# A change to a kernel

A Trainium2 kernel in raw Bass. Each change is traced through the code before it is run; then its result is given, and at the end why.

## The inputs

From the reference program:

~~~python
D_MODEL = 1024
BATCH = 1
SEQ = 256
DEPTH = 2
N_HEADS = 16
QK_NOPE_DIM = 64
QK_ROPE_DIM = 32
QK_DIM = QK_NOPE_DIM + QK_ROPE_DIM
V_HEAD_DIM = 64
Q_LORA_RANK = 384
KV_LORA_RANK = 256
ROPE_THETA = 10000.0
Q_BLOCK = 128
HYENA_WIDTH = 1024
HYENA_ORDER = 2
SHORT_CONV_WIDTH = 3
FILTER_EMB_DIM = 33
FILTER_HIDDEN = 64
DECAY_TARGET = 1e-2
FAST_DECAY_PCT = 0.3
SLOW_DECAY_PCT = 1.5
N_EXPERTS = 16
EC_CAPACITY_FACTOR = 2
EXPERT_FF = 1408
N_BRANCHES = 2
RMS_EPS = 1e-6
COL_Q = 0
COL_KV = COL_Q + Q_LORA_RANK
COL_KROPE = COL_KV + KV_LORA_RANK
COL_HYENA = COL_KROPE + QK_ROPE_DIM
COL_GATE = COL_HYENA + (HYENA_ORDER + 1) * HYENA_WIDTH
IN_COLS = COL_GATE + N_BRANCHES * D_MODEL
kernel_name = "hybrid_mla_hyena_ec_moe_encoder"
~~~

The reference program's inputs, by name, type and shape:

~~~text
x: float32 [1, 256, 1024]
norm1_w: float32 [2, 1024]
w_in: float32 [2, 1024, 5792]
q_a_norm_w: float32 [2, 384]
w_q_b: float32 [2, 384, 1536]
kv_a_norm_w: float32 [2, 256]
w_kv_b: float32 [2, 256, 2048]
q_norm_w: float32 [2, 96]
k_norm_w: float32 [2, 96]
short_conv_w: float32 [2, 3, 3072]
short_conv_b: float32 [2, 3072]
filt_w1: float32 [2, 33, 64]
filt_b1: float32 [2, 64]
filt_freq1: float32 [2, 64]
filt_w2: float32 [2, 64, 64]
filt_b2: float32 [2, 64]
filt_freq2: float32 [2, 64]
filt_w3: float32 [2, 64, 2048]
filt_skip: float32 [2, 2, 1024]
w_attn_branch: float32 [2, 1024, 1024]
w_hyena_branch: float32 [2, 1024, 1024]
w_out: float32 [2, 1024, 1024]
norm2_w: float32 [2, 1024]
router_w: float32 [2, 1024, 16]
expert_w_gate: float32 [2, 16, 1024, 1408]
expert_w_up: float32 [2, 16, 1024, 1408]
expert_w_down: float32 [2, 16, 1408, 1024]
~~~

## The kernel

This version passes the check below. Parts that the changes do not touch are left out, as marked.

~~~python
from contextlib import ExitStack
import concourse.bass as bass
from concourse import mybir
F32 = mybir.dt.float32
ALU = mybir.AluOpType
ACT = mybir.ActivationFunctionType
AX = mybir.AxisListType
ds = bass.ds
P = 128
D, S, DEPTH = 1024, 256, 2
SB, DB = S // P, D // P
NH, NOPE, ROPE, VD = 16, 64, 32, 64
# ... lines 13 to 91 left out
EP = 32
W_N = DB + DB * EP
def build(nc, x, vecs, fvecs, qkw_in, consts_in, decay_in, w_lat, w_q_b, units_in,
          filt12, filt3, filt3_next, w_ga, w_gbu, w_down, w_down_last, out):
    with ExitStack() as ctx:
# ... lines 97 to 114 left out
        ps_t = ctx.enter_context(nc.psum_tensor("ps", [P, 8, 512], F32))
        def bank(b, n=512, off=0, rows=P, row0=0):
            return ps_t[row0:row0 + rows, b, off:off + n]
# ... lines 118 to 222 left out
        wout_psum xmid_dve n2_dve norm2_rms xn2_act xn2T_psum xn2T_dve xn2T_act lgT_psum lgT_dve lg_psum lmax_dve lexp_act
# ... lines 224 to 234 left out
        def _(sp):
            for L in range(DEPTH):
# ... lines 237 to 335 left out
                sp.wait_ge(s["lgT_psum"], (L + 1) * SB)
# ... lines 337 to 407 left out
        def _(pe):
            mm = nc.tensor.matmul
# ... lines 410 to 414 left out
            def unread(count):
                for _ in range(count):
                    mm(bank(7, S), late[:, 0:P], late[:, 0:S], start=True, stop=True)
            def filter_hidden(L, k):
                if k == 0:
                    pe.wait_ge(s["dft_in"], 16)
                    pe.wait_ge(s["filt_in"], 16 * (L + 1))
                    mm(bank(7, S), w12[L][0:33, 0:P], cst[0:33, C_FEAT:C_FEAT + S],
                       start=True, stop=True).then_inc(s["filt_psum"], 1)
                else:
                    pe.wait_ge(s["consts_in"], 16)
                    pe.wait_ge(s["sin_act"], 2 * L + 1)
                    mm(bank(7, S), w12[L][:, 64:64 + P], h1T[L], start=True, stop=True).then_inc(s["filt_psum"], 1)
            def filter_time(L, it):
# ... lines 429 to 434 left out
                for t in range(SB):
# ... lines 436 to 441 left out
                    m = mm(bank(t), h, w, start=True, stop=True)
# ... lines 443 to 446 left out
            def filter_spectrum(L, it, f, bank0):
# ... lines 448 to 450 left out
                for par in range(2):
                    m = mm(bank(bank0 + par, rows=NK), basis(par, f), hflt[L][it % 2][:, par], start=True, stop=True)
                m.then_inc(s["dft_psum"], 1)
            def filter_sum(L, it, b, off):
# ... lines 455 to 457 left out
                for j in range(4):
                    m = mm(bank(b, 1, off + j), habs[L][:, j * P:(j + 1) * P], ones, start=True, stop=True)
# ... lines 460 to 484 left out
            for L in range(DEPTH):
# ... lines 486 to 499 left out
                for t in range(SB):
                    for i in range(DB):
# ... lines 502 to 505 left out
                        mm(bank(4 + 2 * t, QR + ROPE), xw[:, i, t * P:(t + 1) * P], m1[:, i, 0:QR + ROPE],
                           start=i == 0, stop=i == DB - 1)
                    for i in range(DB):
                        m = mm(bank(5 + 2 * t, KVR), xw[:, i, t * P:(t + 1) * P], m1[:, i, QR + ROPE:LAT],
                               start=i == 0, stop=i == DB - 1)
                    if t == 0:
                        pe.wait_ge(s["r_dve"], L + 1)
                        for tt_ in range(SB):
                            m = mm(bank(2, P, tt_ * P), n1[:, tt_:tt_ + 1].to_broadcast([P, P]), ident, start=True, stop=True)
# ... lines 515 to 529 left out
                def half_block(b, k):
                    n, j = 1 + b // 4, b % 4
                    for i in range(4 * k, 4 * k + 4):
                        m = mm(bank(b % 2, S), unit8(L, n)[:, i, j * P:(j + 1) * P], xnT[:, i],
# ... lines 534 to 549 left out
                for g in range(6):
# ... lines 551 to 553 left out
                    for i in range(QB):
                        m = mm(bank((3 + g) % 7), latT[:, i, t * P:(t + 1) * P], m2[L][:, i, c * 512:(c + 1) * 512],
# ... lines 556 to 561 left out
                for g in range(8):
# ... lines 563 to 567 left out
                    for i in range(KVB):
                        m = mm(bank((3 + g % 6) % 7), latT[:, QB + i, t * P:(t + 1) * P], wkv[:, i, c * 512:(c + 1) * 512],
# ... lines 570 to 581 left out
                def gate_product(i, g, dst):
                    for k in range(DB):
                        m = mm(dst, unit8(L, 7 + 2 * (i // 4) + g)[:, k, i % 4 * P:(i % 4 + 1) * P], xnT[:, k],
# ... lines 585 to 593 left out
                def scores(G):
# ... lines 595 to 597 left out
                    for t in range(SB):
                        for hd in range(HEADS):
                            k = slice(NOPE * (hd % 2), NOPE * (hd % 2 + 1))
                            mm(bank(3 + hd, S, t * S), qkT[k, hd // 2, t * P:(t + 1) * P], qkT[k, hd // 2, S:2 * S],
                               start=t == 0, stop=False)
                    for t in range(SB):
                        for hd in range(HEADS):
                            k = slice(ROPE * hd, ROPE * (hd + 1))
                            m = mm(bank(3 + hd, S, t * S), qkT[k, 2, t * P:(t + 1) * P], qkT[k, 2, S:2 * S],
# ... lines 607 to 614 left out
                def values(G, pair):
# ... lines 616 to 619 left out
                    for kb in range(SB):
                        for hd in range(2):
                            m = mm(bank(7, S, rows=VD, row0=VD * hd), v_t[:, kb, (2 * g + hd) * VD:(2 * g + hd + 1) * VD],
# ... lines 623 to 668 left out
                def to_spectrum(it):
# ... lines 670 to 676 left out
                    for f in range(2):
                        for par in range(2):
                            m = mm(bank(2 * f + par, rows=NK), basis(par, f), z_t[:, c, par], start=True, stop=True)
                        m.then_inc(s["zf_psum"], 1)
                def from_spectrum(it):
# ... lines 682 to 684 left out
                    for j in range(4):
                        for par in range(2):
                            for f in range(2):
                                a = C_IF + (2 * par + f) * P
                                m = mm(bank(5 + j // 2, P, (j % 2) * S + par * P), yf[:, 2 * par + f, j * P:(j + 1) * P],
                                       cst[0:NK, a:a + P], start=f == 0, stop=f == 1)
                        if j % 2:
                            m.then_inc(s["y_psum"], 1)
                def branch(i, g):
                    c, j = i // 4, i % 4
                    n = 11 + 2 * c + g
                    if j == 0:
                        unit_arrived(L, n)
                    if i < 2 and g == 0:
                        pe.wait_ge(s["b_dve"], (L + 1) * 8)
                    elif i < 2:
                        pe.wait_ge(s["post_dve"], (L + 1) * 4 + FREE)
                    elif g == 0:
                        pe.wait_ge(s["merged_dve"], L * 8 + i - 1)
                    for k in range(DB):
                        m = mm(bank(2 * (i % 2) + 1, S, g * S), unit8(L, n)[:, k, j * P:(j + 1) * P],
                               (uT if g else aT)[:, k], start=k == 0, stop=k == DB - 1)
                    if g == 1:
                        m.then_inc(s["branch_psum"], 1)
                def own_filter(it):
                    if it < 3:
                        filter_time(0, it + 1)
                    for f in range(2):
                        filter_spectrum(0, it, f, 3 + 2 * f)
                    if it == 0:
                        pe.wait_ge(s["sig_act"], 1)
                    filter_sum(0, it, 2, 0)
                if L == 0:
                    filter_time(0, 0)
                    next_gates()
                    for it in range(3):
                        own_filter(it)
                    z_transposed(0)
                    for f in range(2):
                        filter_spectrum(0, 3, f, 3 + 2 * f)
                    z_transposed(1)
                    filter_sum(0, 3, 2, 0)
                else:
                    z_transposed(0)
                    next_gates()
                    z_transposed(1)
                next_gates()
                to_spectrum(0)
                next_gates()
                next_gates()
                to_spectrum(1)
                next_gates()
                from_spectrum(0)
                next_gates()
                z_transposed(2)
                next_gates()
                to_spectrum(2)
                next_gates()
                from_spectrum(1)
                next_gates()
                z_transposed(3)
                next_gates()
                to_spectrum(3)
                next_gates()
                from_spectrum(2)
                next_gates()
                branch(0, 0)
                next_gates()
                next_gates()
                from_spectrum(3)
                branch(1, 0)
                branch(0, 1)
                branch(1, 1)
                for i in range(2, DB):
                    branch(i, 0)
                    branch(i, 1)
                def w_out(t, c, k0, k1):
                    if t == 0 and k0 == 0:
                        unit_arrived(L, 15 + c)
                    for k in range(k0, k1):
                        if t == 0 and c == 0 and k == DB - 1:
                            pe.wait_ge(s["merged_dve"], (L + 1) * 8)
                        m = mm(bank(4 + 2 * t + c), mT[:, k, t * P:(t + 1) * P], unit8(L, 15 + c)[:, k],
                               start=k == 0, stop=k == DB - 1)
                    if k1 == DB:
                        m.then_inc(s["wout_psum"], 1)
                def x_transposed(t, c):
                    pe.wait_ge(s["xmid_dve"], L * 4 + 2 * t + c + 1)
                    for b in (2 * c, 2 * c + 1):
# ... lines 774 to 788 stand in the diff
                       start=True, stop=True).then_inc(s["lg_psum"], 1)
                pe.wait_ge(s["merged_dve"], L * 8 + 7)
                pe.wait_ge(s["consts_in"], 16)
                w_out(0, 0, 0, DB)
                w_out(0, 1, 0, DB)
                w_out(1, 0, 0, DB)
# ... lines 795 to 808 stand in the diff
                    return mm(bank(4 + k), ident, x3[:, t, c * HW:(c + 1) * HW], start=True, stop=False)
                held(0)
                pe.wait_ge(s["aff_dve"], (L + 1) * SB)
                for t in range(SB):
                    m = tp(bank(0, P, t * P, rows=E), aff[:, t], ident)
                m.then_inc(s["affT_psum"], 1)
                pe.wait_ge(s["consts_in"], 16)
                for k in range(1, 4):
                    m = held(k)
                m.then_inc(s["x_held_psum"], 1)
                pe.wait_ge(s["left_dve"], L + 1)
                for t in range(SB):
                    m = tp(bank(1, E, t * E), work[:, t * P:(t + 1) * P], ident[0:E, 0:E])
                m.then_inc(s["leftT_psum"], 1)
                pe.wait_ge(s["dft_in"], 16)
                pe.wait_ge(s["picked_dve"], L + 1)
                tri = cst[:, C_TRI:C_TRI + P]
                mm(bank(0, SB * E, S), tri, picked, start=True, stop=False)
                mm(bank(0, E, S + E), ones.to_broadcast([P, P]), picked[:, 0:E], start=False,
                   stop=True).then_inc(s["rank_psum"], 1)
                def group(g, last):
                    pe.wait_ge(s["pick_dve"], L * NG + g + 1)
                    pe.wait_ge(s["xn2_act"], (L + 1) * SB)
                    pe.wait_ge(s["o_act"], L * E + g * GROUP + FREE)
                    pe.wait_ge(s["o_dve"], L * E + g * GROUP + FREE)
                    def picked_rows(b):
                        if b >= 2:
                            pe.wait_ge(s["xs_dve"], 4 * (L * NG + g) + b - 1 + FREE)
                        for i in (2 * b, 2 * b + 1):
                            for t in range(SB):
                                m = mm(bank(b % 2, P, (i % 2) * P), xn2[:, t, i * P:(i + 1) * P], pick[:, t],
                                       start=t == 0, stop=t == SB - 1)
                        m.then_inc(s["xs_psum"], 1)
                    picked_rows(0)
                    picked_rows(1)
                    if g:
                        picked_rows(2)
                        picked_rows(3)
                    for q in range(GROUP):
                        e = g * GROUP + q
                        n = L * E + e
                        def product(b, w, i):
                            for j in range(CT):
                                row, c0 = w[i], j * FT
                                if b == 3 and e == 1 and i >= DB - 2 and (i == DB - 1 or j >= 2):
                                    row, c0 = xt, (i - 1) * FF - HELD_AT + j * FT
                                elif b == 3 and e == 1 and i == DB - 3 and j < 3 and L == DEPTH - 1:
                                    row, c0 = cst, C_F + j * FT
                                m = mm(bank(b, QW[j], rows=CAP, row0=CAP * j), xs[:, i, q * CAP:(q + 1) * CAP],
                                       row[:, c0:c0 + QW[j]], start=i == 0, stop=i == DB - 1)
                            return m
                        home = int(second_home(L, e))
                        if home == 0:
                            pe.wait_ge(wga_in[0], L * 8 * E + 8 * e + 32)
                        elif L < DEPTH - 1 and e >= E - 2:
                            pe.wait_ge(wga_in[1], 8 * E + 16 * (e - E) + 96)
                        else:
                            pe.wait_ge(wga_in[1], L * (8 * E + 80) + 8 * (e - 1) + 80)
                        ahead = FILTER_STEPS[q]
                        if q == 2:
                            pe.wait_ge(s["wga_third_in"], 48 * (L + 1))
                        if L == DEPTH - 1 and last and q == GROUP - 1:
                            pe.wait_ge(s["wga_last_in"], 16)
                        pe.wait_ge(s["sil_act"], n + FREE)
                        for i in range(DB):
                            if e == 0 and i == 4:
                                picked_rows(2)
                                picked_rows(3)
                            if q == 0 and i % 2 == 0:
                                pe.wait_ge(s["xs_dve"], 4 * (L * NG + g) + i // 2 + 1 + FREE)
                            m = product(2, wg[home], i)
                            if e == 0 and i in (0, 3, 5):
                                m.then_inc(s["gate_rows"], 1)
                        m.then_inc(s["gate_done"], 1)
                        if last and L < DEPTH - 1 and ahead[0] is not None:
                            filter_ahead(L + 1, ahead[0], n)
                        pe.wait_ge(s["hid_dve"], n + FREE)
                        product(3, wu[home], 0).then_inc(s["gate_a"], 1)
                        pe.wait_ge(s["wgbu_in"], 16 * (L * E + 1 + e))
                        for i in range(1, DB):
# ... lines 889 to 922 left out
                        for b in range(FB):
                            for c in range(2):
                                for j in range(len(TILES[b])):
                                    m = mm(bank(c, rows=CAP, row0=CAP * j),
# ... lines 927 to 940 left out
                def to_tokens(n, k, t, c):
                    if n - L * E < HELD:
                        mm(bank(4 + k), gselT[:, t * P:(t + 1) * P], o_sb[:, c * 512:(c + 1) * 512],
# ... lines 944 to 946 left out
                    mm(bank(6 + k % 2), gselT[:, t * P:(t + 1) * P], o_sb[:, c * 512:(c + 1) * 512],
                       start=True, stop=True).then_inc(s["y2_psum"], 1)
                def last_output(n):
                    def tiles(c, r0, r1):
                        for r in range(r0, r1):
                            b, j = r // CT, r % CT
                            m = mm(bank(5 - c % 2, QC, rows=CAP, row0=CAP * j), hT[:, b * P + CAP * j:b * P + CAP * (j + 1)],
# ... lines 954 to 956 left out
                    def quarter_to_tokens(c):
                        pe.wait_ge(s["x_dve"], n * 4 + max(c - 1, 0) + X_FREE)
                        for t in range(SB):
                            m = mm(bank(6 + c % 2, QC, t * QC), gselT[:, t * P:(t + 1) * P], o_sb[:, c * QC:(c + 1) * QC],
# ... lines 961 to 996 left out
        def _(act):
# ... lines 998 to 1011 left out
            for L in range(DEPTH):
# ... lines 1013 to 1056 left out
                def odd_filter(M, it, banks):
                    n, c = it // 2, it % 2
                    for f in range(2):
                        act.wait_ge(s["dft_psum"], M * 8 + 2 * it + f + 1)
                        af(spec[M][0:NK, n, 2 + f, c * HW:(c + 1) * HW], bank(banks[f] + 1, rows=NK),
# ... lines 1062 to 1141 left out
                def odd_z(it):
                    if it >= 1:
                        act.wait_ge(s["prod_dve"], L * 4 + it)
                    for f in range(2):
                        act.wait_ge(s["zf_psum"], L * 8 + 2 * it + f + 1)
                        af(ab[:, 2 + f], bank(2 * f + 1, rows=NK), ACT.Copy).then_inc(s["odd_act"], 1)
# ... lines 1148 to 1180 left out
                def scaled_copies(t, b):
                    act.wait_ge(s["xn2T_psum"], L * 8 + 4 * t + b + 1)
                    for i in (2 * b, 2 * b + 1):
                        m = af(aT[:, i, t * P:(t + 1) * P], bank(b, P, (i % 2) * S + t * P), ACT.Copy,
                               scale=fvec[:, W_N2 + i:W_N2 + i + 1])
                    m.then_inc(s["xn2T_act"], 1)
# ... lines 1187 to 1195 left out
                scaled_copies(0, 1)
                scaled_copies(0, 3)
# ... lines 1198 to 1200 left out
                scaled_copies(1, 1)
                squares(1, 1)
                root(1)
                scaled_copies(1, 3)
# ... lines 1205 to 1217 left out
                def expert(e, last, ahead=(), held=False):
# ... lines 1219 to 1222 left out
                    af(sil[0:ROWS_LAST, 2 * P:FT], bank(2, P, 2 * P, rows=ROWS_LAST),
# ... lines 1224 to 1261 left out
        def _(dve):
# ... lines 1263 to 1273 left out
            def sine_argument(L, k):
# ... lines 1275 to 1277 left out
                ts(a, bank(7, S, rows=64), vec[0:64, c:c + 1], vec[0:64, c + 1:c + 2], ALU.add, ALU.mult)
# ... lines 1279 to 1300 left out
            def filter_parts(L, it, banks, sums):
                n, c = it // 2, it % 2
                cs = slice(c * HW, (c + 1) * HW)
                for f in range(2):
                    dve.wait_ge(s["hodd_act"], L * 8 + 2 * it + f + 1)
                    even, odd = bank(banks[f], rows=NK), spec[L][0:NK, n, 2 + f, cs]
# ... lines 1307 to 1337 left out
            for L in range(DEPTH):
# ... lines 1339 to 1485 left out
                def sums(it):
                    dve.drain()
                    for f in range(2):
                        dve.wait_ge(s["odd_act"], L * 8 + 2 * it + f + 1)
                        even, odd = bank(2 * f, rows=NK), ab[:, 2 + f]
# ... lines 1491 to 1503 left out
                    tt(terms_f[0], terms_f[0], terms_f[1], ALU.subtract)
                    dve.drain()
                    tt(terms_f[1], ab_f[0], ab_f[1], ALU.add).then_inc(s["prod_dve"], 1)
                def spectrum(it):
                    dve.drain()
                    if it >= 1:
                        dve.wait_ge(s["y_psum"], L * 8 + 2 * it)
                    for par, op in enumerate((ALU.add, ALU.subtract)):
                        m = tt(yf[:, 2 * par:2 * par + 2], terms[:, 0:2], terms[:, 2:4], op)
                    m.then_inc(s["yf_dve"], 1)
                def gate_z(it):
                    n, c = it // 2, it % 2
                    for jj in range(2):
                        dve.wait_ge(s["y_psum"], L * 8 + 2 * it + jj + 1)
                        b0 = 4 * c + 2 * jj
                        for r in range(2):
                            k = n * DB + b0 + r
                            in_time = uT[:, b0 + r].rearrange("p (m two) -> p m two", two=2)
                            stt(in_time, in_time, hskip[:, k:k + 1],
                                bank(5 + jj, S, r * S).rearrange("p (two m) -> p m two", two=2), ALU.mult, ALU.add)
                        dve.drain()
                        for r in range(2):
                            k = n * DB + b0 + r
                            m = stt(uT[:, b0 + r], uT[:, b0 + r], hinv[:, k:k + 1], uT[:, 8 * (n + 1) + b0 + r],
                                    ALU.mult, ALU.mult)
                    m.then_inc(s["post_dve"], 1)
                sums(0)
                products(0)
                spectrum(0)
                sums(1)
                gate_z(0)
                products(1)
                spectrum(1)
                sums(2)
                gate_z(1)
                products(2)
                spectrum(2)
                sums(3)
                products(3)
                gate_z(2)
                spectrum(3)
                gate_z(3)
                for i in range(DB):
                    dve.wait_ge(s["sig_act"], L * 8 + i + 1)
                    dve.wait_ge(s["branch_psum"], L * 8 + i + 1)
                    gm = gm_t[:, i % 2]
                    tt(gm, sg[i], bank(2 * (i % 2) + 1), ALU.mult)
                    dve.drain()
                    tt(mT[:, i], gm[:, 0:S], gm[:, S:2 * S], ALU.add).then_inc(s["merged_dve"], 1)
                def x_mid(k):
                    t, c = k // 2, k % 2
                    dve.wait_ge(s["wout_psum"], L * 4 + k + 1)
                    xc = x3[:, t, c * 512:(c + 1) * 512]
                    tt(xc, xc, bank(4 + k), ALU.add).then_inc(s["xmid_dve"], 1)
                def scaled_copies(t, b):
                    dve.wait_ge(s["xn2T_psum"], L * 8 + 4 * t + b + 1)
                    for i in (2 * b, 2 * b + 1):
                        m = ts(aT[:, i, t * P:(t + 1) * P], bank(b, P, (i % 2) * S + t * P),
                               fvec[:, W_N2 + i:W_N2 + i + 1], None, ALU.mult)
                    m.then_inc(s["xn2T_dve"], 1)
                def logits_by_k(t):
                    dve.wait_ge(s["lgT_psum"], L * SB + t + 1)
                    copy(lgT[:, t * P:(t + 1) * P], bank(4, P, t * P)).then_inc(s["lgT_dve"], 1)
                def inverse_norm(t):
                    dve.wait_ge(s["norm2_rms"], L * SB + t + 1)
                    recip(n2[:, t:t + 1], n2[:, 2 + t:3 + t]).then_inc(s["n2_dve"], 1)
                def largest(t):
                    dve.wait_ge(s["lg_psum"], L * SB + t + 1)
                    reduce(lmax[:, t:t + 1], bank(5 + t, E, t * E), AX.X, ALU.max, negate=True)
                    dve.drain()
                    tt(lmax[:, t:t + 1], lmax[:, t:t + 1], n2[:, t:t + 1], ALU.mult).then_inc(s["lmax_dve"], 1)
                def affinities(t):
                    dve.wait_ge(s["lexp_act"], L * SB + t + 1)
                    recip(lmax[:, 2 + t:3 + t], lmax[:, 2 + t:3 + t])
                    dve.drain()
                    ts(aff[:, t], aff[:, t], lmax[:, 2 + t:3 + t], None, ALU.mult).then_inc(s["aff_dve"], 1)
                dve.wait_ge(s["fvec_in"], 16 * (L + 1))
                x_mid(0)
                x_mid(1)
                x_mid(2)
# ... lines 1584 to 1594 stand in the diff
                affinities(0)
                affinities(1)
                dve.wait_ge(s["affT_psum"], L + 1)
                left = bank(0, S, rows=E)
                for _ in range(CAP // 8):
                    nc.vector.max(top8, left)
                    dve.drain()
                    m = nc.vector.match_replace(work, top8, left, -1.0)
                    dve.drain()
                    left = work
                m.then_inc(s["left_dve"], 1)
                dve.wait_ge(s["leftT_psum"], L + 1)
                ts(picked, bank(1, SB * E), 0.0, None, ALU.is_lt).then_inc(s["picked_dve"], 1)
                dve.wait_ge(s["rank_psum"], L + 1)
                dve.drain()
                tt(pos_flat, picked, bank(0, SB * E, S), ALU.mult)
                dve.drain()
                def group(g, last, first=False):
                    for t in range(SB):
                        m = tt(pick[:, t].rearrange("p (q c) -> p q c", q=GROUP),
                               cst[:, C_IOTA:C_IOTA + P].rearrange("p (q c) -> p q c", q=GROUP),
                               pos[:, t, ds(g * GROUP, GROUP)].unsqueeze(2).to_broadcast([P, GROUP, CAP]),
                               ALU.is_equal)
                    m.then_inc(s["pick_dve"], 1)
                    for b in range(4):
                        dve.wait_ge(s["xs_psum"], 4 * (L * NG + g) + b + 1)
                        tt(xs[:, 2 * b:2 * b + 2], bank(b % 2, S).rearrange("p (i c) -> p i c", i=2),
                               fvec[:, W_N2 + 2 * b:W_N2 + 2 * b + 2].unsqueeze(2).to_broadcast([P, 2, P]),
                               ALU.mult).then_inc(s["xs_dve"], 1)
                    for q in range(GROUP):
                        e = g * GROUP + q
                        n = L * E + e
                        for t in range(SB):
                            m = ts(gsel[:, t], cst[:, C_IOTA:C_IOTA + P], pos[:, t, ds(e, 1)],
                                   aff[:, t, ds(e, 1)], ALU.is_equal, ALU.mult)
                        m.then_inc(s["gsel_dve"], 1)
                        if last and L < DEPTH - 1 and FILTER_STEPS[q][0] is not None:
                            filter_ahead(L + 1, FILTER_STEPS[q][0])
                        dve.wait_ge(s["sil_act"], n + 1 + FREE)
                        dve.wait_ge(s["up_done"], n + 1 + FREE)
                        tt(hid_e[:, 0:2 * P], sil[:, 0:2 * P], bank(3, 2 * P), ALU.mult)
                        tt(hid_e[0:ROWS_LAST, 2 * P:FT], sil[0:ROWS_LAST, 2 * P:FT],
                           bank(3, P, 2 * P, rows=ROWS_LAST), ALU.mult).then_inc(s["hid_dve"], 1)
                        dve.wait_ge(s["hT_psum"], n + 1)
                        held = first and q < HELD
                        copy(hT[:, 0:2 * P + ROWS_LAST], bank(1 if held else 5, 2 * P + ROWS_LAST)).then_inc(s["hT_dve"], 1)
                        if last and L < DEPTH - 1:
                            filter_ahead(L + 1, FILTER_STEPS[q][1])
                        if last and q == GROUP - 1:
                            last_output(n)
                            return
                        dve.wait_ge(s["o_psum"], n + 1 + FREE)
                        copy(o_sb[:, 512:1024], bank(1)).then_inc(s["o_dve"], 1)
                        for k in range(4):
                            t, c = k // 2, k % 2
                            if held and q < HELD - 1:
                                continue
                            dve.wait_ge(s["y2_psum"], n * 4 + k + 1)
                            xc = x3[:, t, c * 512:(c + 1) * 512]
                            if held:
                                copy(xc, bank(4 + k)).then_inc(s["x_dve"], HELD)
                            else:
                                tt(xc, xc, bank(6 + k % 2), ALU.add).then_inc(s["x_dve"], 1)
                def last_output(n):
                    def added(c):
                        dve.wait_ge(s["y2_psum"], n * 4 + c + 1)
                        xc = x3[:, :, c * QC:(c + 1) * QC]
                        tt(xc, xc, bank(6 + c % 2).rearrange("p (t c) -> p t c", t=SB), ALU.add).then_inc(s["x_dve"], 1)
                    dve.wait_ge(s["o_quarter_psum"], L * 3 + 2)
                    copy(o_sb[:, QC:2 * QC], bank(4, QC)).then_inc(s["o_second_dve"], 1)
                    added(0)
                    dve.wait_ge(s["o_quarter_psum"], L * 3 + 3)
                    copy(o_sb[:, 2 * QC:3 * QC], bank(5, QC)).then_inc(s["o_dve"], 1)
                    for c in range(1, 4):
                        added(c)
                group(0, False, True)
                with dve.Fori(1, NG - 1) as g:
                    group(g, False)
                group(NG - 1, True)
def constants():
# ... lines 1675 to 1703 left out
    c[:, C_SUM:C_SUM + E] = np.arange(P)[:, None] % EP == np.arange(E)[None]
# ... lines 1705 to 1710 left out
def kernel(**inputs):
# ... lines 1712 to 1728 left out
    router = np.pad(k_major(a["router_w"]), ((0, 0), (0, 0), (0, 0), (0, EP - E)))
# ... lines 1730 to 1739 left out
    def half(w, c0):
        return w[..., c0:c0 + HW].reshape(DEPTH, P, UNIT)
    w_a, w_h, w_o = k_major(a["w_attn_branch"]), k_major(a["w_hyena_branch"]), k_major(a["w_out"])
    for c in range(2):
        units += [half(w_in, hy0 + p * D + c * HW) for p in range(3)]
    for c in range(2):
        units += [half(w_in, gate0 + c * HW), half(w_in, gate0 + D + c * HW)]
    for c in range(2):
        units += [half(w_a, c * HW), half(w_h, c * HW)]
    units += [half(w_o, 0), half(w_o, HW)]
# ... lines 1750 to 1774 left out
~~~

## The check

Each version is built for the chip and then run in the instruction-level simulator with its race detector on. The run must end, and the outputs must be finite and agree with the reference within bounds. A version can fail by a data race, a semaphore race, a deadlock, NaN or inf, wrong values, a read of memory that it has not written, or a refusal by the build. The simulator fills memory that was never written with NaN and refuses most reads of bytes that still belong to an earlier tile.

## Change 1, to the kernel above

~~~diff
--- before.py
+++ after.py
@@ -774,15 +774,16 @@
                         for i in (2 * b, 2 * b + 1):
                             m = tp(bank(b, P, i % 2 * S + t * P), x3[:, t, i * P:(i + 1) * P], ident)
                         m.then_inc(s["xn2T_psum"], 1)
-                def logits_by_k(t):
-                    for i in range(DB):
-                        if i % 4 == 0:
-                            pe.wait_ge(s["xn2T_dve"], 4 * L + 2 * t + 1 + i // 4)
-                            pe.wait_ge(s["xn2T_act"], 4 * L + 2 * t + 1 + i // 4)
-                        m = mm(bank(4, P, t * P, rows=EP, row0=EP * (i % 4)),
+                def logits_half(t, half):
+                    pe.wait_ge(s["xn2T_dve"], 4 * L + 2 * t + 1 + half)
+                    pe.wait_ge(s["xn2T_act"], 4 * L + 2 * t + 1 + half)
+                    for n in range(4):
+                        i = n + 4 * half
+                        m = mm(bank(4, P, t * P, rows=EP, row0=EP * n),
                                fvec[:, W_RT + i * EP:W_RT + (i + 1) * EP], aT[:, i, t * P:(t + 1) * P],
-                               start=i < 4, stop=i >= 4)
-                    m.then_inc(s["lgT_psum"], 1)
+                               start=half == 0, stop=half == 1)
+                    if half:
+                        m.then_inc(s["lgT_psum"], 1)
                 def logits(t):
                     pe.wait_ge(s["lgT_dve"], 2 * L + t + 1)
                     mm(bank(5 + t, E, t * E), lgT[:, t * P:(t + 1) * P], cst[:, C_SUM:C_SUM + E],
@@ -795,14 +796,15 @@
                 x_transposed(0, 0)
                 x_transposed(0, 1)
                 w_out(1, 1, 0, 3)
+                x_transposed(1, 0)
+                w_out(1, 1, 3, DB)
                 pe.wait_ge(s["fvec_in"], 16 * (L + 1))
-                logits_by_k(0)
-                x_transposed(1, 0)
-                w_out(1, 1, 3, 6)
+                logits_half(0, 0)
+                logits_half(0, 1)
+                x_transposed(1, 1)
+                logits_half(1, 0)
                 logits(0)
-                w_out(1, 1, 6, DB)
-                x_transposed(1, 1)
-                logits_by_k(1)
+                logits_half(1, 1)
                 logits(1)
                 def held(k):
                     t, c = k // 2, k % 2
@@ -1584,11 +1586,11 @@
                 scaled_copies(0, 0)
                 scaled_copies(0, 2)
                 inverse_norm(0)
+                scaled_copies(1, 0)
+                x_mid(3)
                 logits_by_k(0)
-                scaled_copies(1, 0)
+                scaled_copies(1, 2)
                 largest(0)
-                x_mid(3)
-                scaled_copies(1, 2)
                 inverse_norm(1)
                 logits_by_k(1)
                 largest(1)
~~~

### Trace

1. The diff, hunk by hunk.
- PE helper: `logits_by_k(t)` becomes `logits_half(t, half)`. It touches bank 4 at columns t*P, row quadrants EP*n, and the semaphores xn2T_dve, xn2T_act and lgT_psum.
- PE order: `x_transposed(1, 0)` (banks 0, 1) and the whole rest of `w_out(1, 1)` (bank 7) move ahead of the logits. `x_transposed(1, 1)` (banks 2, 3) and `logits_half(1, 0)` (bank 4) move ahead of `logits(0)` (bank 5).
- DVE order: `scaled_copies(1, 0)` (bank 0) and `x_mid(3)` (bank 7) move ahead of `logits_by_k(0)` (reads bank 4). `scaled_copies(1, 2)` (bank 2) moves ahead of `largest(0)` (bank 5).

2. Does the helper compute the same thing? For half=0, n=0..3 gives i=0..3, rows 0, 32, 64, 96, start=True, stop=False. For half=1, i=4..7 falls on the same rows with start=False, stop=True. The old loop had `row0=EP * (i % 4)`, `start=i < 4`, which is the same set. Each group has its own 32-partition quadrant. By the Trainium skill's PSUM page, first_mm clears bits over the bank for the quadrants written, so the four groups do not disturb each other. The increment of lgT_psum comes once per t, when `half` is 1. The arithmetic is unchanged.

3. Are the aT operands ready? Half 0 of t reads aT[:, 0..3], written by DVE for b=0 (i=0,1) and ACT for b=1 (i=2,3). The waits are 4L+2t+1 on both counters. DVE's new order is (0,0), (0,2), (1,0), (1,2), so counts 1, 2, 3, 4 at L=0 still name those copies. ACT's printed order is (0,1), (0,3), (1,1), (1,3), also 1 to 4. `logits_half(1, 0)` waits for 3 and 3, and `logits_half(1, 1)` for 4 and 4. Every read is covered.

4. Could the new order deadlock? L=0.
- PE: `x_transposed(0, 0)` needs xmid_dve 1 and `x_transposed(0, 1)` needs 2. `x_transposed(1, 0)` needs 3, from `x_mid(2)`, and `x_mid(2)` needs wout_psum 3, issued earlier. `w_out(1, 1, 3, DB)` then raises wout_psum to 4.
- DVE: `scaled_copies(1, 0)` needs xn2T_psum 5, given by the first bank of `x_transposed(1, 0)`. `x_mid(3)` needs wout_psum 4, given. `logits_by_k(0)` needs lgT_psum 1, given after the t=0 copies.
- PE `x_transposed(1, 1)` needs xmid_dve 4, given. DVE `scaled_copies(1, 2)` needs xn2T_psum 7, given. `largest(0)` needs lg_psum 1, from `logits(0)`, whose preceding `logits_half(1, 0)` needs DVE 3 and ACT 3, and whose own wait is lgT_dve 1. All come earlier.
The ACT lines 1187 to 1200 are only partly printed. No cycle shows in what is printed. L=1 shifts each number by its per-layer amount, with the same order.

5. Are the output banks free? `w_out` filled bank 4 for `x_mid(0)`, bank 5 for `x_mid(1)` and bank 6 for `x_mid(2)`. The first logits write to bank 4 follows the xmid_dve wait for 1, `logits(0)` in bank 5 follows the wait for 2, and `logits(1)` in bank 6 follows the wait for 3. Bank 7 holds the open `w_out(1, 1)` group, which nothing else here touches. Its split is now 0..2 then 3..7, a complete sum.

6. What now orders `x_transposed(1, 0)` against the readers of banks 0 and 1? It writes `bank(b, P, i % 2 * S + t * P)` with b=0, 1 and t=1: columns 128..255 and 384..511. The t=0 readers take columns 0..127 and 256..383 of the same banks: DVE `scaled_copies(0, 0)` on bank 0, ACT `scaled_copies(0, 1)` on bank 1. The bytes are disjoint, but the banks and all four quadrants are the same.
Formerly `logits_by_k(0)` stood between, and its waits for xn2T_dve 2 and xn2T_act 2 meant that every t=0 copy had completed. Now PE goes from `x_transposed(0, 1)` through `w_out(1, 1, 0, 3)`, which waits on nothing, to `x_transposed(1, 0)`, whose only wait is xmid_dve 3. That increment belongs to `x_mid(2)`, which stands before `scaled_copies(0, 0)` in DVE's queue. It says nothing about that copy, and nothing about ACT's.
So the PE write to bank 0 and the DVE read of bank 0 are unordered, and likewise PE against ACT on bank 1. The skill's PSUM page says that a TensorE write and a VectorE or ScalarE access in one bank and quadrant at once raise a collision even at disjoint columns, and that the hardware does not arbitrate.

7. Can timing alone keep them apart? If `x_mid(2)` completes late, DVE begins `scaled_copies(0, 0)` at the very moment xmid_dve 3 releases PE's transposes into bank 0. The three matmuls of `w_out(1, 1, 0, 3)` may already be finished by then. Overlap is therefore natural rather than remote.

8. Are banks 2 and 3 affected too? `x_transposed(1, 1)` follows `logits_half(0, 1)`, which waits for 2 and 2, so `scaled_copies(0, 2)` and `(0, 3)` have finished. Those two banks are properly ordered.

9. What about bank 4? DVE `logits_by_k(0)` runs `copy(lgT[:, t * P:(t + 1) * P], bank(4, P, t * P))`, reading columns 0..127 over all partitions. PE `logits_half(1, 0)` writes columns 128..255 of bank 4. Formerly `logits(0)`, with its wait for lgT_dve 1, stood before the t=1 logits. Now `logits_half(1, 0)` comes first. Its waits are xn2T_dve 3, from `scaled_copies(1, 0)`, which now precedes `logits_by_k(0)` on DVE, and xn2T_act 3. xmid_dve 4 from `x_mid(3)` also precedes the copy. None reports the bank 4 read as done. This is a second unordered pair in one bank. The later `logits_half(1, 1)` does come after `logits(0)` and its lgT_dve wait, so it is ordered.

10. Would lgT values be damaged by the new start=True? It clears bits, not data, and the t=0 groups have ended. As a matter of bytes the values would stand, so wrong numbers are not the first symptom.

11. Weighing. Semaphore counts, operand readiness, accumulation and absence of a cycle all hold. Two bank orderings were lost: banks 0/1 (step 6) and bank 4 (step 9). The bank 0/1 pair is met first, already in layer 0. The remaining doubt is that the bytes are disjoint, so a report depends on the check treating an unordered or overlapping access to one bank as a conflict. The forecast is a data race in the form of a PSUM bank conflict.

Verdict before the run: it fails with a data race (chance of passing: 14 in 100).

### Result

The version failed with a data race.

~~~text
PsumBankConflict: PSUM bank conflict (core 0): PE WRITE(ps) and the earlier DVE READ(ps) both use PSUM bank 0, partitions 0-31, and nothing orders them: the earlier instruction is DVE instruction #347 and engine PE is only synchronized with DVE instructions through #345.
Prior Instruction I-8094 : DVE TensorScalarPtr out=[dt.float32@region_set+16128:[[27136, 128], [1, 128]]] in=[dt.float32@ps_set+256:[[4096, 128], [1, 128]], dt.float32@fvec_set+1:[[264, 128], [1, 1]]] op0=AluOpType.mult reverse0=False op1=AluOpType.bypass reverse1=False apply_transpose=False is_tensor_scalar_addr=False is_scalar_tensor_tensor=False is_tensor_tensor_scan=False negate_second_output=False  update:S[xn2T_dve]++1
Current Instruction I-1578 :  PE Matmult wait:S[xmid_dve]>=3 out=[dt.float32@ps_set+128:[[4096, 128], [1, 128]]] in=[dt.float32@consts_set:[[1618, 128], [1, 128]], dt.float32@x_set+1024:[[2048, 128], [1, 128]]] start_tensor_calc=True stop_tensor_calc=True is_transpose=True tile_size=(128, 128) tile_position=(0, 0) 
~~~

## Trying a fix

Step 6 found it: PE's `xmid_dve` wait for 3 covers DVE only through #345, while #347, `scaled_copies(0, 0)`, still reads bank 0; ACT's bank 1 read is equally loose. Step 9's bank 4 slip needs mending too. PE must wait for `xn2T_dve`, `xn2T_act` and `lgT_dve`.

~~~diff
--- before.py
+++ after.py
@@ -797,4 +797,6 @@
                 x_transposed(0, 1)
                 w_out(1, 1, 0, 3)
+                pe.wait_ge(s["xn2T_dve"], 4 * L + 1)
+                pe.wait_ge(s["xn2T_act"], 4 * L + 1)
                 x_transposed(1, 0)
                 w_out(1, 1, 3, DB)
@@ -803,4 +805,5 @@
                 logits_half(0, 1)
                 x_transposed(1, 1)
+                pe.wait_ge(s["lgT_dve"], 2 * L + 1)
                 logits_half(1, 0)
                 logits(0)
~~~

The first `xn2T` counts complete the t=0 reads of banks 0 and 1 before PE rewrites them; `lgT_dve` does so for bank 4. The awaited copies need only transposes and logits already issued, so the printed code shows no cycle. No count changes, and the reordered work stays in place. The left-out ACT lines 1198 to 1200 remain the main risk, since a wait there on the first logits would deadlock. A pass is likely. Chance of passing: 88 in 100.

The patched version passed the check.

The check passes with no race or deadlock, so the cycle feared from the left-out lines 1198 to 1200, a guess, did not occur. The patch cures both bank orderings, giving up that PE/DVE/ACT overlap; the bank 4 wait was not tested alone, and nothing ran on a chip. "need only transposes and logits already issued" is false: `inverse_norm(0)` and `x_mid(3)`, ahead of `logits_by_k(0)`, need `norm2_rms` and `wout_psum`.

## Why change 1 failed

The rule is that two engines may not touch one PSUM bank and quadrant without an order between them, disjoint columns included. The Trainium skill's PSUM page states it. Before the change, `logits_by_k(0)` on PE guarded banks 0 and 1 with its `xn2T` waits for 2, and `logits(0)` guarded bank 4.

A chip would be harmed when the accesses overlap: the page measured collision errors and wrong read data. This kernel on a chip was not run.

The trace in hindsight. The forecast was right. Step 6 decided it, with the exact pair and the exact wait. The result settles the doubt left in step 11: disjoint bytes in one bank do draw a report.

Step 9's second fault, in bank 4, was not reported by the failing run. The printed code supports it, and the patched version closes it with a wait on `lgT_dve` ahead of `logits_half(1, 0)`, but no run tested that hunk alone.

Step 4 rested partly on unprinted ACT lines; the pass of the patched version shows no cycle there. Step 5's claim that nothing else touches bank 7 covers printed lines only. Step 7 reasons about timing that no run shows.

To carry over. When PE work that writes PSUM is moved ahead of a block holding waits, list the last access, read or write, to each target bank and quadrant on every other engine, disjoint columns included. Check that a remaining wait covers that access, for example by naming an increment on it or on a later compute instruction of its queue, as the old waits for 2 did; an increment on an earlier instruction of that queue does not by itself.
